# A change to a kernel

A Trainium2 kernel in Tile. Each change is traced through the code before it is run; then its result is given, and at the end why.

## The inputs

From the reference program:

~~~python
D_MODEL = 1024
BATCH = 1
SEQ = 2048
DEPTH = 2
CHUNK = 64
N_META = 16
Q_BLOCK = 128
HEAD_DIM = 64
SB_HEADS = 8
MLA_HEADS = 8
MLA_NOPE = 64
MLA_ROPE = 32
MLA_V = 64
MLA_Q_RANK = 256
MLA_KV_RANK = 256
ROPE_BASE = 10000.0
SWA_HEADS = 8
SWA_KV_HEADS = 2
WINDOW = 128
WINDOW_CHUNKS = WINDOW // CHUNK
BAND_BACK = WINDOW + CHUNK
FOX_HEADS = 8
FORGET_BIAS_INIT = 3.0
A_WIDTH = SB_HEADS * HEAD_DIM
B_WIDTH = MLA_HEADS * MLA_V
C_WIDTH = SWA_HEADS * HEAD_DIM
C_KV_WIDTH = SWA_KV_HEADS * HEAD_DIM
D_WIDTH = FOX_HEADS * HEAD_DIM
EVEN_WIDTH = A_WIDTH + B_WIDTH
ODD_WIDTH = C_WIDTH + D_WIDTH
EVEN_IN = 3 * A_WIDTH + MLA_Q_RANK + MLA_KV_RANK + MLA_ROPE + EVEN_WIDTH
ODD_IN = C_WIDTH + 2 * C_KV_WIDTH + 3 * D_WIDTH + FOX_HEADS + ODD_WIDTH
N_EVEN = (DEPTH + 1) // 2
N_ODD = DEPTH // 2
DN_ALPHA = (2 * DEPTH) ** 0.25
DN_BETA = (8 * DEPTH) ** -0.25
LN_EPS = 1e-5
RMS_EPS = 1e-6
NEG = -1e30
kernel_name = 'hybrid_chunk_causal_sb_mla_swa_fox'
def setup_inputs(seed: int = 0) -> dict:
    key = jax.random.key(seed)
    ks = jax.random.split(key, 15)
    nrm = lambda k, shape, scale: jax.random.normal(k, shape, jnp.float32) * scale
    return {
        'x': nrm(ks[0], (BATCH, SEQ, D_MODEL), 1.0),
        'meta_tokens': nrm(ks[1], (N_META, D_MODEL), 1.0),
        'w_in_even': nrm(ks[2], (N_EVEN, D_MODEL, EVEN_IN), D_MODEL ** -0.5),
        'g_cq': 1.0 + nrm(ks[3], (N_EVEN, MLA_Q_RANK), 0.02),
        'g_ckv': 1.0 + nrm(ks[4], (N_EVEN, MLA_KV_RANK), 0.02),
        'w_uq': nrm(ks[5], (N_EVEN, MLA_Q_RANK, MLA_HEADS * (MLA_NOPE + MLA_ROPE)), MLA_Q_RANK ** -0.5),
        'w_ukv': nrm(ks[6], (N_EVEN, MLA_KV_RANK, MLA_HEADS * (MLA_NOPE + MLA_V)), MLA_KV_RANK ** -0.5),
        'w_out_even': nrm(ks[7], (N_EVEN, EVEN_WIDTH, D_MODEL), DN_BETA * EVEN_WIDTH ** -0.5),
        'w_in_odd': nrm(ks[8], (N_ODD, D_MODEL, ODD_IN), D_MODEL ** -0.5),
        'b_forget': FORGET_BIAS_INIT + nrm(ks[9], (N_ODD, FOX_HEADS), 0.1),
        'sink_logits': nrm(ks[10], (N_ODD, SWA_HEADS), 0.5),
        'w_out_odd': nrm(ks[11], (N_ODD, ODD_WIDTH, D_MODEL), DN_BETA * ODD_WIDTH ** -0.5),
        'ln_gain': 1.0 + nrm(ks[12], (DEPTH, D_MODEL), 0.02),
        'ln_bias': nrm(ks[13], (DEPTH, D_MODEL), 0.02),
    }
def setup_inputs(seed=0):
    import zlib
    import numpy as np
    out = dict(_drawn_inputs(seed))
    spreads = {}
    factors = {'meta_tokens': 8.0,
     'g_cq': 8.0,
     'g_ckv': 8.0,
     'w_uq': 4.824,
     'w_ukv': 4.195,
     'b_forget': 64.0,
     'sink_logits': 24.509}
    for name, (base, spread) in spreads.items():
        noise = np.random.default_rng([zlib.crc32(name.encode()), seed]).standard_normal(out[name].shape)
        drawn = base * np.exp(spread * noise) if base else spread * noise
        out[name] = __import__('jax').numpy.asarray(drawn.astype(out[name].dtype))
    for name, factor in factors.items():
        out[name] = (out[name] * factor).astype(out[name].dtype)
    return out
~~~

## The kernel

This version passes the check below. Parts that the changes do not touch are left out, as marked.

~~~python
import heapq
from collections import deque
from contextlib import ExitStack
import numpy as np
import concourse.bass as bass
import concourse.tile as tile
from concourse import mybir
from concourse.bass_isa import ReduceOp
from concourse.masks import make_identity
F32 = mybir.dt.float32
F16 = mybir.dt.float16
BF16 = mybir.dt.bfloat16
# ... lines 13 to 17 left out
D = 1024
SEQ = 2048
META = 16
NT = SEQ + META
NTILE = SEQ // 128
NBLK = 4
NPAIR = 4
HD = 64
ROPE = 32
ALPHA = 4.0 ** 0.25
LN_EPS = 1e-5
RMS_EPS = 1e-6
TINY = 2.0 ** -20
# ... lines 31 to 37 stand in the diff
    return c0, (528 if t == 0 else 512)
# ... lines 39 to 66 left out
    def inv(self, s, mul=1.0):
        nc = self.nc
        r = self.scratch()
        nc.vector.tensor_scalar(
            r.bitcast(I32), s.bitcast(I32), -1.0, float(254 * 2 ** 23), ALU.mult, ALU.add
        )
        return self.scal(r, mul)
# ... lines 74 to 77 left out
    def scal(self, a, c):
        o = self.col()
        self.nc.vector.tensor_scalar(o, a, c, None, ALU.mult)
        return o
# ... lines 82 to 85 left out
class Flow:
# ... lines 87 to 90 left out
        self.load = dict.fromkeys("ADGS", 0.0)
# ... lines 92 to 99 stand in the diff
            self.kick(e)
    def kick(self, e):
        if self.q[e] and self.busy[e] <= self.t:
            _, _, ns, fn, then, lat = heapq.heappop(self.q[e])
            self.busy[e] = self.t + ns
            fn()
            def end():
# ... lines 107 to 112 left out
        end = self.t + ns
# ... lines 114 to 145 left out
    def get(self, fn, k=1):
        self.q.append((k, fn))
        self.pump()
    def free(self, k=1):
        self.used -= k
        self.pump()
# ... lines 152 to 158 left out
def act(n, ap=False, sb=False):
    return 0.834 * n + 50.0 + (93.0 if ap else 0.0) + (42.0 if sb else 0.0)
def dve(n):
# ... lines 162 to 167 stand in the diff
    with ExitStack() as ctx, tc.manual_schedule():
        K = Kern(tc, io, ctx)
        K.run(stop)
class Kern:
    def __init__(self, tc, io, ctx):
        self.tc, self.nc, self.io, self.ctx = tc, tc.nc, io, ctx
# ... lines 174 to 176 left out
        self.small = self.pool(ctx, "small", 8)
        self.ps = ctx.enter_context(tc.tile_pool(name="ps", bufs=2, space=PSUM))
        self.p2 = Pow2(nc, self.const, self.small)
# ... lines 180 to 186 left out
        self.half = c.tile([128, 1], F32, name="half")
# ... lines 188 to 193 stand in the diff
    def masks(self):
        nc = self.nc
        self.mask = {}
        for i, n in enumerate(("sb", "fox", "mla")):
            st = self.small.tile([128, 128], F32, name=f"mst{i}", tag="mst", bufs=1)
# ... lines 199 to 202 left out
    def pool(self, es, name, bufs=1, side="left"):
        return es.enter_context(self.tc.tile_pool(name=name, bufs=bufs, side=side, reuse_waits="tile"))
# ... lines 205 to 287 left out
        for ns in gen:
# ... lines 289 to 296 left out
    def poll(self, cond, fn, every=300.0):
        if cond():
            fn()
        else:
            self.f.at(every, lambda: self.poll(cond, fn, every))
    def psP(self):
        return self.ps.tile([128, 512], F32, name="psP", tag="P", bufs=2)
    def psS(self):
        return self.ps.tile([128, 512], F32, name="psS", tag="S", bufs=4)
    def psO(self):
        return self.ps.tile([128, 128], F32, name="psO", tag="O", bufs=2)
    def dma(self, out, in_, then=None, lat=DLAT, pr=None, eng=None):
        self.f.job("S", DMA, lambda: self.nc.sync.dma_start(out=out, in_=in_), then, pr, lat)
    def adma(self, out, in_, then=None, lat=DLAT, pr=None):
        self.f.job("A", 180.0, lambda: self.nc.scalar.dma_start(out=out, in_=in_), then, pr, lat)
    def pdma(self, out, in_, then=None, lat=DLAT, pr=None):
        self.f.job("G", 1050.0, lambda: self.nc.gpsimd.dma_start(out=out, in_=in_), then, pr, lat)
    def allreduce(self, m, then, pr=None):
        r = self.small.tile([128, 1], F32, name="amr", tag="amr")
        self.f.job("G", 400.0, lambda: self.nc.gpsimd.partition_all_reduce(r, m, 128, ReduceOp.absmax), lambda: then(r), pr)
    def absmax(self, out, src, axis, n, then, pr=None):
        self.f.job("D", dve(n), lambda: self.nc.vector.tensor_reduce(out, src, axis=axis, op=ALU.max, apply_absolute_value=True), then, pr)
    def split(self, src, s, hi, lo, n, then=None, pr=None):
# ... lines 320 to 322 left out
            lambda: f.job("D", dve(n), lambda: nc.vector.scalar_tensor_tensor(lo, src, s, hi, ALU.mult, ALU.subtract), then, pr), pr,
# ... lines 324 to 338 left out
            def fn():
                for j, st in enumerate(g.st):
                    nc.vector.tensor_reduce(mm[:, j:j + 1], st[:, :, :g.width], axis=AX.XY, op=ALU.max, apply_absolute_value=True)
                if k > 1:
                    nc.vector.tensor_reduce(mm[:, 0:1], mm[:, :k], axis=AX.X, op=ALU.max)
            f.job("D", k * dve(8 * g.width), fn, lambda: self.allreduce(mm[:, 0:1], lambda r: scale(g, r), f.t + LATE), f.t + LATE)
        def scale(g, r):
            def fn():
                g.s = self.p2.from_max(r)
            f.job("D", 250.0, fn, lambda: spl(g), f.t + LATE)
# ... lines 349 to 362 left out
    def group(self, src, width=128, norm=False):
        g = Bag()
        g.src = src if isinstance(src, list) else [src]
        g.width, g.norm, g.ready, g.nready = width, norm, False, False
        return g
    def maxnorm(self, parts, g, after=None):
        nc, f = self.nc, self.f
        mx = self.small.tile([128, 24], F32, name="nmx", tag="nmx", bufs=3)
# ... lines 371 to 378 left out
                e, ns, eng = "G", gps(k * n), nc.gpsimd
# ... lines 380 to 382 left out
            def fn():
                for kt in range(k):
                    nc.tensor.matmul(ps[:, :n], lhsT=self.ones, rhs=sq[:, kt, :n], start=kt == 0, stop=kt == k - 1)
# ... lines 386 to 392 left out
                    f.job("D", 100.0, lambda: nc.vector.tensor_reduce(mx[:, 23:24], mx[:, :len(parts)], axis=AX.X, op=ALU.max), root)
            f.job("D", dve(n), lambda: nc.vector.tensor_reduce(mx[:, i:i + 1], ps[:, :n], axis=AX.X, op=ALU.max), end)
        r = self.small.tile([128, 1], F32, name="nr", tag="nr")
        def root():
            f.job("G", 150.0, lambda: nc.gpsimd.tensor_tensor(r, mx[:, 23:24], self.half, ALU.pow), fin)
        def fin():
            def fn():
                g.nb = self.p2.mul(r, self.p2.inv(g.s), 1.02)
                g.nready = True
                if after:
                    after()
# ... lines 404 to 416 left out
    def mm3(self, out, kts, st, mv, n, cut=6):
# ... lines 418 to 426 left out
    def proj_T(self, wt, kts, col, mv, t, emit, width=128):
        for o, n in self.halves(t):
            yield from self.bank()
            ps = self.psP()
            hold = self.hold()
            yield from self.mm3(
                ps[:width, :n], kts, lambda kt, x: wt[x][:, kt, col:col + width],
                lambda kt, x: mv(x)[:, kt, o:o + n], n,
            )
            def end(hold=hold):
# ... lines 437 to 443 stand in the diff
        nc = self.nc
# ... lines 445 to 447 left out
        ps = self.psP()
        hold = self.hold()
# ... lines 450 to 468 left out
        yield acc
# ... lines 470 to 476 stand in the diff
        sc = lambda x: scale[64 * x:64 * x + 64] if ap else scale
        def emit(ps, o, n, end):
            pr = f.t - EARLY
            left = [2]
            hold = self.hold()
# ... lines 482 to 504 left out
    def late(self, blk, fn):
        b, self.blk = self.blk, blk
        fn()
        self.blk = b
    def q_block(self, wt, kts, col, mv, t, scale=QS):
# ... lines 510 to 513 left out
    def k_block(self, wt, kts, col, mv, t, scale=QS):
# ... lines 515 to 523 left out
        src = ps[:r, 0:128].rearrange("p (a b) -> p a b", b=64)
# ... lines 525 to 531 left out
        pr.V[u] = v
# ... lines 533 to 538 left out
    def vm_tile(self, pr):
# ... lines 540 to 542 left out
        def go():
            pr.VM = vm
            for j in range(8):
# ... lines 546 to 563 stand in the diff
            return [(SEQ, 0, True)]
# ... lines 565 to 582 left out
    def qk(self, ps, hd, u, spans, Q, KV, mask=None):
# ... lines 584 to 586 left out
        ns = 0.0
        first = True
# ... lines 589 to 603 left out
        end = c + w + (META if meta else 0)
# ... lines 605 to 615 left out
        e.it, e.pcol, e.hd, e.ch, e.first, e.last, e.done = it, pcol, hd, ch, first, last, done
# ... lines 617 to 620 left out
        e.pr = self.f.t
# ... lines 622 to 639 left out
        e.P, e.ready = P, True
# ... lines 641 to 645 left out
        p, it = e.p, e.it
# ... lines 647 to 651 left out
        p.nb = 2 * p.nt + (1 if p.hb else 0)
# ... lines 653 to 664 left out
                self.shl.get(lambda: self.pv_tile(p, self.hl.tile([128, 1152], F16, name="hl", tag="hl")))
# ... lines 666 to 679 left out
        for fn in p.wait:
# ... lines 681 to 683 left out
        it.hm = self.hl.tile([128, 1152], F16, name="hm", tag="hm", bufs=2)
        q, it.hmq = it.hmq, []
        for fn in q:
            fn()
    def pv_hi(self, e):
        nc, f, it, p = self.nc, self.f, e.it, e.p
# ... lines 690 to 704 left out
            def fn():
                if e.nt:
                    eng.tensor_tensor(t[:r, a + w:a + 2 * w], e.P[:r, e.pcol:e.pcol + w], t[:r, a:a + w], ALU.subtract)
                if e.meta:
                    eng.tensor_tensor(mb[:, :, 2 + e.hd, :], src, mb[:, :, e.hd, :], ALU.subtract)
# ... lines 710 to 719 left out
    def pv_tr(self, p):
        r = p.it.r
        p.p = self.pt.tile([128, 9, 128], F16, name="pt", tag="pt")
        p.ready = False
        self.mulq.append(p)
        def tr():
            self.nc.sync.dma_start_transpose(out=p.p[:, :p.nb, :r], in_=p.t[:r, :128 * p.nb])
        def got():
# ... lines 728 to 735 stand in the diff
            if it.po is None:
                if self.sO.full():
                    if not self.omul:
                        self.omul = True
                        self.sO.get(self.got_o)
# ... lines 741 to 751 left out
        nc, it, p, r = self.nc, x.it, x.p, x.it.r
# ... lines 753 to 768 left out
        it = Bag()
        it.u, it.r, it.pr = u, tile_cols(u)[1], pr
        it.po, it.hm, it.hmq, it.pack, it.lastpack = None, None, [], None, None
        it.t0 = self.f.t
        it.bias = self.lobias
# ... lines 774 to 779 left out
            f.job("G", gps(128), lambda: nc.gpsimd.tensor_tensor(t[:r, 1, :], m[:r], t[:r, 0, :], ALU.subtract),
                  lambda: f.at(SLACK, lambda: self.dma(self.io["mx"][c:c + r, pair], t[:r], done)))
        f.job("A", act(128, sb=True), lambda: nc.scalar.copy(t[:r, 0, :], m[:r]), lo)
    def sb_item(self, pr, u, done):
# ... lines 784 to 786 left out
        it = self.new_item(pr, u)
# ... lines 788 to 791 left out
            def fn():
                nc.vector.scalar_tensor_tensor(m[:r], it.po[:r], pr.fm[:r], pr.G[u][:r], ALU.mult, ALU.mult)
# ... lines 794 to 799 left out
        it.mix = mix
        for hd in range(2):
            prev = [None]
            left = [2] * (len(chs) - 1) + [1]
            def read(i, left=left):
                left[i] -= 1
                if not left[i]:
                    self.spc.free()
            for i, ch in enumerate(chs):
                n = ch[1] + (META if ch[2] else 0)
                while self.sS.full():
                    yield None
                self.sS.take()
# ... lines 813 to 819 stand in the diff
        r, pr = it.r, it.pr
# ... lines 821 to 823 left out
        def sig1():
            nc.scalar.activation(b[:r, 1:n + 1], ps[:r, :n], AF.Sigmoid, scale=pr.scn[:r])
# ... lines 826 to 841 left out
                f.job("D", dve(n), lambda: nc.vector.tensor_tensor(pc[:r, :n], ps[:r, :n], pc[:r, :n], ALU.mult), mulled, e.pr)
# ... lines 843 to 848 left out
    def sm_item(self, pr, u, mask, done):
        nc, f = self.nc, self.f
        while pr.VM is None:
# ... lines 852 to 858 stand in the diff
            while self.srow.full():
                yield None
            self.srow.take()
            row = self.rows.tile([128, NT], F32, name="srow", tag="srow")
            mx = self.small.tile([128, 8], F32, name="smx", tag="smx")
# ... lines 864 to 872 left out
            for i, ch in enumerate(chs):
# ... lines 874 to 880 left out
                def evac(ps=ps, n=n, o=o, j=j, sp=sp, row=row, mx=mx, hd=hd):
# ... lines 882 to 885 left out
                    else:
                        for x, (kb, ko, w, oo) in enumerate(sp):
                            nc.vector.tensor_tensor_reduce(
                                row[:r, o + oo:o + oo + w], ps[:r, oo:oo + w], pr.cum[kb][hd][:r, ko:ko + w],
                                1.0, -3e38, ALU.add, ALU.max, mx[:r, j + x:j + x + 1],
                            )
                def after(soft=soft):
                    self.sS.free()
                    soft.left -= 1
# ... lines 895 to 901 stand in the diff
                yield ns
    def sm_soft(self, it, hd, row, n, mx, nmx, es):
        nc, f, r = self.nc, self.f, it.r
        sc, nsc = it.pr.sc, it.pr.nsc
        pr = es[0].pr
        st = self.small.tile([128, 8], F32, name="smt", tag="smt")
        def fn():
            m = mx[:r, 0:1]
            if nmx > 1:
                nc.vector.tensor_reduce(st[:r, 0:1], mx[:r, :nmx], axis=AX.X, op=ALU.max)
# ... lines 912 to 937 stand in the diff
            def done():
# ... lines 939 to 944 left out
    def need(self, kb, qb):
        def fn(m):
            if m >= 16:
                return -1
            k = 4 * ((m - kb) // 4) + 3 if m >= kb else -1
            return max(k, m - qb)
        return fn
    def work_pools(self, es, tag, hl=3, pt=4, kp=5, vp=22, qp=2, gp=9):
        P = lambda n, b: self.pool(es, n + tag, b)
        self.hl = P("hl", hl)
        self.pt = P("pt", pt)
        self.mx = P("mx", 3)
        self.sg = P("sg", 2)
        self.kp = P("kp", kp)
        self.vp = P("vp", vp)
        self.qp = P("qp", qp)
        self.gp = P("gp", gp)
        self.shl, self.spt, self.shm = Slots(hl), Slots(pt), Slots(2)
    def load_x(self, es):
        nc, f, io = self.nc, self.f, self.io
        xp = self.pool(es, "xst", 1)
        st = [xp.tile([128, 8, blk_cols(t)[1]], F32, name=f"xst{t}") for t in range(NBLK)]
        mx = self.small.tile([128, 8], F32, name="xmx", tag="xmx", bufs=1)
# ... lines 968 to 976 left out
        def scale(r):
            def fn():
                self.sx = self.xn.s = self.p2.from_max(r)
            f.job("D", 250.0, fn, lambda: [spl(t) for t in range(NBLK)])
# ... lines 981 to 1001 left out
    def phase_sb(self):
        nc, io, f = self.nc, self.io, self.f
        es = ExitStack()
        hp = self.pool(es, "hT0", 1, "right")
        self.hT = [[hp.tile([128, 8, blk_cols(t)[1]], F16, name=f"h0_{x}_{t}") for t in range(NBLK)] for x in range(2)]
# ... lines 1007 to 1027 left out
        self.spc = Slots(3)
        def units(pr):
            g = pr.g
            def fn():
                pr.ug = self.p2.mul(self.sx, g["g"].s, QS)
                pr.uv = self.p2.mul(self.sx, g["v"].s, QS)
                pr.ugm = self.p2.mul(self.sx, g["m"].s, QS)
                pr.isg = self.p2.inv(pr.ug, QS)
                pr.isgm = self.p2.inv(pr.ugm, QS)
                self.ugm[pr.i] = pr.ugm
# ... lines 1038 to 1045 left out
            def fn():
                iqk = self.p2.inv(self.p2.mul(g["q"].s, g["k"].s))
                isx2 = self.p2.inv(self.p2.mul(self.sx, self.sx))
                pr.scp = self.p2.mul(iqk, isx2, 2.0 ** 50 * HD ** -0.5)
                pr.scn = self.p2.scal(pr.scp, -1.0)
# ... lines 1051 to 1099 left out
        A, P = [], []
# ... lines 1101 to 1119 left out
        nc, io, f = self.nc, self.io, self.f
# ... lines 1121 to 1134 left out
            def scale(r):
                def fn():
                    g.s = self.p2.from_max(r)
                f.job("D", 250.0, fn, spl)
# ... lines 1139 to 1151 left out
        p2, s = self.p2, [g.s for g in self.mg]
# ... lines 1153 to 1160 left out
    def cq_block(self, t, cqg, krg):
        nc, io, f = self.nc, self.io, self.f
        def tail(ps, pk, u, end):
# ... lines 1164 to 1192 left out
            def los():
                nc.vector.tensor_tensor(hl[:r, 512:1024], cn[:r, :512], hl[:r, 0:512], ALU.subtract)
                nc.vector.tensor_tensor(kb[:, :, 1, :], src, kb[:, :, 0, :], ALU.subtract)
            def tr():
                pt = self.pt.tile([128, 9, 128], F16, name="cpt", tag="pt")
                def got():
                    self.shl.free()
# ... lines 1200 to 1206 stand in the diff
            s3 = lambda: f.job("G", 300.0, root, s4, p)
# ... lines 1208 to 1216 left out
        def gen():
# ... lines 1218 to 1229 left out
            for u in self.tiles_of(t):
# ... lines 1231 to 1236 left out
                yield from self.proj_tok(
                    [(krg.w[0], 0, 64)], u, self.hmv(t), range(8),
                    lambda pk, end, u=u, box=box: tail(box[0][0], pk, u, lambda: [box[0][1](), end()]),
                )
            if t == 3:
                self.swst.free()
        return gen
# ... lines 1244 to 1250 stand in the diff
        qrp = self.pool(es, "qrp", 1)
        rp = self.pool(es, "rope", 1)
        k2p = self.pool(es, "k2p", 1)
        k2, kr3 = {}, {}
        for t in range(NBLK):
            c0, wd = blk_cols(t)
# ... lines 1257 to 1263 stand in the diff
        self.lobias = 0.0
# ... lines 1265 to 1267 left out
        for p in range(NPAIR):
            pr = Bag()
            pr.i = 4 + p
            pr.V, pr.G, pr.Q, pr.KV, pr.cum = {}, {}, {}, {}, None
            pr.VM = None
            pr.sc, pr.nsc = self.msc, self.mnsc
            pr.n = Bag()
            pr.n.s, pr.n.nready = self.mg[1].s, False
            pairs.append(pr)
# ... lines 1277 to 1283 stand in the diff
                f.at(80000, lambda: self.poll(lambda: self.wog.s is not None, lambda: self.wo_split(0)))
        for p, pr in enumerate(pairs):
            pr.fgready = False
# ... lines 1287 to 1312 left out
                f.job("G", 1200.0, lambda: nc.gpsimd.tensor_tensor(rq[0][:, :wd], rq[0][:, :wd], rq[1][:, :wd], ALU.add),
                      lambda: f.job("A", act(wd, sb=True), lambda: nc.scalar.copy(qr[t][0][:, :wd], rq[0][:, :wd]), lo))
            def lo():
                f.job("D", dve(wd), lambda: nc.vector.tensor_tensor(qr[t][1][:, :wd], rq[0][:, :wd], qr[t][0][:, :wd], ALU.subtract),
                      lambda: [fin(), hold()])
# ... lines 1318 to 1324 left out
                    f.job("D", dve(n), lambda: nc.vector.scalar_tensor_tensor(
                        rq[x][:, o:o + n], ps[:, :n], 2.0 ** -24, tb[x][:, o:o + n], ALU.mult, ALU.mult), got, f.t - EARLY)
                yield from self.proj_T(self.wq, kts, 512 + 256 * x + 64 * p, lambda y: cq[y][:, 0:2, :], t, ev)
        def pblock(p, t):
            pr = pairs[p]
            c0, wd = blk_cols(t)
            def gen():
# ... lines 1332 to 1334 left out
                load_cq(m + 1)
# ... lines 1336 to 1354 stand in the diff
                )
                pr.KV[t] = (ka, kb, None, k2a, k2b, kr3[t])
                qa, qb, q2a, q2b = [self.qp.tile([128, 528], F16, name=n, tag=n) for n in ("qa", "qb", "q2a", "q2b")]
                hold2 = self.hold()
                def q2r():
                    r0 = 64 * (p % 2)
                    def fn():
                        for x in range(2):
                            nc.vector.tensor_copy(q2a[64 + 32 * x:96 + 32 * x, :wd], qr[t][x][r0:r0 + 32, :wd])
                            nc.vector.tensor_copy(q2b[32 * x:32 + 32 * x, :wd], qr[t][x][r0 + 32:r0 + 64, :wd])
# ... lines 1365 to 1374 left out
                for u in self.tiles_of(t):
                    yield from self.proj_tok(
                        [(self.wk, 512 + 128 * p, 128)], u, lambda y: cq[y][:, 2:4, :], kts,
                        lambda ps, end, u=u: self.v_evac(ps, u, pr, end),
                    )
            return gen
        A, P = [], []
        for p in range(NPAIR):
            pr = pairs[p]
            for t in range(NBLK):
                A.append(self.ablock(
# ... lines 1386 to 1392 stand in the diff
        nc, io, f = self.nc, self.io, self.f
# ... lines 1394 to 1396 left out
        def one(kt):
            st = self.wst.tile([128, 8, 128], F32, name="wst", tag="wst").rearrange("p a b -> p (a b)")
            m = self.small.tile([128, 1], F32, name="amx", tag="amx")
            def scale(r):
                self.swst.free()
                def fn():
                    so[kt] = self.p2.from_max(r)
                    if len(so) == 8:
                        g.s = so
                f.job("D", 250.0, fn)
# ... lines 1407 to 1410 left out
        nc, io, f = self.nc, self.io, self.f
        g = self.wog
        sc = {}
# ... lines 1414 to 1434 left out
    def phase_out(self, layer):
        nc, io, f = self.nc, self.io, self.f
# ... lines 1437 to 1463 left out
        def load(i):
            c, r = tile_cols(tiles[i])
            xt = lp.tile([128, 1024], F32, name="xres", tag="xres")
            b = ld[i] = Bag()
            b.xt, b.ready = xt, 0
# ... lines 1469 to 1479 stand in the diff
            c, r = tile_cols(u)
            yield from self.until(lambda: i in ld and ld[i].ready == 2)
            mt, xt = ld[i].mt, ld[i].xt
            st = self.small.tile([128, 16], F32, name="bst", tag="bst")
            def half(ps, hf):
                sl = slice(512 * hf, 512 * hf + 512)
                def fn():
                    nc.vector.scalar_tensor_tensor(xt[:r, sl], ps[:r], g.iU[:r], xt[:r, sl], ALU.mult, ALU.add)
                    nc.vector.bn_stats(st[:r, 6 * hf:6 * hf + 6], xt[:r, sl])
                def after():
                    self.sP.free()
                    if hf == 1:
                        f.job("D", 250.0, stats, lambda: f.job("G", 150.0, root, norm))
                f.job("D", 2 * dve(520), fn, after)
# ... lines 1494 to 1506 left out
            def done(y):
# ... lines 1508 to 1512 left out
                hl = lp.tile([128, 2, 1024], F16, name="hhl", tag="hhl", bufs=2)
                t = tile_block(u)
# ... lines 1515 to 1527 stand in the diff
        self.stream(self.until(lambda: g.ready))
# ... lines 1529 to 1574 left out
    def phase_fox(self):
# ... lines 1576 to 1594 left out
        def units(pr):
            g = pr.g
# ... lines 1597 to 1606 stand in the diff
            def fn():
                pr.uqk = self.p2.mul(self.p2.mul(self.sh, g["q"].s, QS), self.p2.mul(self.sh, g["k"].s, QS), HD ** 0.5)
                pr.sc = self.p2.inv(pr.uqk)
                pr.nsc = self.p2.scal(pr.sc, -1.0)
            f.job("D", 400.0, fn, None, f.t - EARLY)
        def cums(pr, p, t):
            c0, wd = blk_cols(t)
            pr.cum[t] = []
            for hd in range(2):
# ... lines 1616 to 1622 stand in the diff
            pr = pairs[p]
            def gen():
# ... lines 1625 to 1635 left out
                for u in self.tiles_of(t):
                    def ev(ps, end, u=u):
                        r = tile_cols(u)[1]
                        if u == 16:
                            self.v_evac(ps, u, pr, end)
                            return
                        left = [2]
                        def half():
                            left[0] -= 1
# ... lines 1645 to 1651 stand in the diff
                    qk_units(pr)
                hold = self.hold()
                self.poll(lambda: self.cumready, lambda b=self.blk: self.late(b, lambda: [cums(pr, p, t), hold()]))
# ... lines 1655 to 1660 left out
        A, P = [], []
# ... lines 1662 to 1671 left out
    def phase_swa(self):
# ... lines 1673 to 1698 left out
        def units(pr):
            p, g = pr.p, pr.g
            bias = [bp.tile([128, 512], F32, name=f"bias{hd}", tag=f"bias{hd}") for hd in range(2)]
            def fn():
                pr.uqk = self.p2.mul(self.p2.mul(self.sh, g["q"].s, QS), self.p2.mul(self.sh, gk.s, QS), HD ** 0.5)
                pr.sc = self.p2.inv(pr.uqk)
# ... lines 1705 to 1714 stand in the diff
                    x = self.p2.scal(pr.uqk, 2.0 ** -(heads[hd] + 1))
                    nc.vector.scalar_tensor_tensor(bias[hd], tab[0], x, tab[1], ALU.mult, ALU.add)
                    pr.snk.append(self.p2.mul(sink[:, heads[hd]:heads[hd] + 1], pr.uqk))
            f.job("D", 2600.0, fn, lambda: self.poll(lambda: self.wog.s is not None, lambda: self.wo_split(1)) if p == 3 else None, f.t - EARLY)
        def pblock(p, t):
            pr = pairs[p]
            def gen():
# ... lines 1722 to 1733 left out
                yield from self.q_block(g["q"].w[0], range(8), 0, self.hmv(t), t)
# ... lines 1735 to 1741 stand in the diff
        for p in range(NPAIR):
            pr = pairs[p]
            for t in range(NBLK):
                A.append(self.ablock(self.tiles_of(t, False), lambda u, d, pr=pr: self.swa_item(pr, u, KV, sh, d)))
                P.append(pblock(p, t))
# ... lines 1747 to 1749 left out
    def swa_item(self, pr, u, KV, sh, done):
        nc, f = self.nc, self.f
        t = tile_block(u)
        nw = 256 if u < 15 else 128
# ... lines 1754 to 1760 stand in the diff
            kt = tile_block(u + i)
# ... lines 1762 to 1766 left out
        def head(hd, ps):
            row = self.rows.tile([128, 273], F32, name="wrow", tag="wrow")
            st = self.small.tile([128, 8], F32, name="smx", tag="smx")
            def sc():
                nc.vector.tensor_tensor_reduce(row[:, 0:nw], ps[:, 0:nw], pr.bias[hd][:, 0:nw], 1.0, -3e38, ALU.add, ALU.max, st[:, 0:1])
                mbias = pr.bias[hd][:, 256 + META * (15 - u):256 + META * (16 - u)]
                nc.vector.tensor_tensor_reduce(row[:, nw:n], ps[:, nw:n], mbias, 1.0, -3e38, ALU.add, ALU.max, st[:, 1:2])
                nc.vector.tensor_copy(row[:, n:n + 1], pr.snk[hd])
                nc.vector.tensor_copy(st[:, 2:3], pr.snk[hd])
# ... lines 1776 to 1790 stand in the diff
            def lo():
                d, g = dve(nw + 60), gps(nw + 60)
                eng, name, ns = (nc.vector, "D", d) if f.load["D"] + d < f.load["G"] + g else (nc.gpsimd, "G", g)
                def fn():
                    eng.tensor_tensor(hl[:, o + nw:o + 2 * nw], row[:, :nw], hl[:, o:o + nw], ALU.subtract)
                    eng.tensor_tensor(mb[:, :, 2 + hd, :], src, mb[:, :, hd, :], ALU.subtract)
                f.job(name, ns, fn, after, pri)
            def after():
                self.srow.free()
                left[0] -= 1
                if not left[0]:
                    self.spt.get(tr)
            f.job("A", act(nw, sb=True) + 80, hi, lo, pri)
# ... lines 1804 to 1810 stand in the diff
            def fn():
                for hd in range(2):
                    out = it.po[:, 64 * hd:64 * hd + 64]
                    for i in range(nt):
                        vt = sh.V[u + i]
                        a, b = 2 * nt * hd + i, 2 * nt * hd + nt + i
                        nc.tensor.matmul(out, lhsT=p[:, a, :], rhs=vt[:, hd, 0, :], start=i == 0 and hd == 0, stop=False)
                        nc.tensor.matmul(out, lhsT=p[:, a, :], rhs=vt[:, hd, 1, :], start=False, stop=False)
                        nc.tensor.matmul(out, lhsT=p[:, b, :], rhs=vt[:, hd, 0, :], start=False, stop=False)
                nc.tensor.matmul(it.po, lhsT=p[:, nb - 1, :], rhs=sh.VM, start=False, stop=True)
# ... lines 1821 to 1824 left out
        it.hl = self.hl.tile([128, 1152], F16, name="hl", tag="hl")
        for hd in range(2):
            while self.sS.full() or self.srow.full():
                yield None
            self.sS.take()
# ... lines 1830 to 1836 stand in the diff
    x = np.concatenate([f("meta_tokens"), f("x")[0]], 0)[::-1]
    A = {"xr": x}
# ... lines 1839 to 1916 left out
def kernel(**inputs):
# ... lines 1918 to 1920 left out
    A = _host(inputs)
# ... lines 1922 to 1932 left out
~~~

## The check

Each version is built for the chip and then run in the instruction-level simulator with its race detector on. The run must end, and the outputs must be finite and agree with the reference within bounds. A version can fail by a data race, a semaphore race, a deadlock, NaN or inf, wrong values, a read of memory that it has not written, or a refusal by the build. The simulator fills memory that was never written with NaN and refuses most reads of bytes that still belong to an earlier tile. Tile gives a tile its slot at its first write; tiles of one tag take their slots in the order in which the code first writes them, while other ready work may be reordered; a deadlock over slots is found when the kernel is built.

## Change 1, to the kernel above

~~~diff
--- before.py
+++ after.py
@@ -31,7 +31,8 @@
 BIG = 2.0 ** 100
 E15 = 2.0 ** 15
 QS = 2.0 ** -25
-LAT, DMA, DMAT, DLAT = 70.0, 650.0, 1240.0, 1700.0
+LAT = {"P": 190.0, "A": 145.0, "D": 140.0, "G": 65.0, "S": 0.0}
+DMA, DLAT = 560.0, 1850.0
 EARLY, LATE, XLOAD, SLACK = 3000.0, 20000.0, 4000.0, 1500.0
 def blk_cols(t):
     c0 = SEQ - 512 * (t + 1)
@@ -92,8 +93,9 @@
     def at(self, lag, fn):
         self.n += 1
         heapq.heappush(self.ev, (self.t + lag, self.n, fn))
-    def job(self, e, ns, fn, then=None, pr=None, lat=LAT):
+    def job(self, e, ns, fn, then=None, pr=None, lat=None):
         self.n += 1
+        lat = LAT[e] if lat is None else lat
         heapq.heappush(self.q[e], (self.t if pr is None else pr, self.n, ns, fn, then, lat))
         if e != "P":
             self.load[e] += ns
@@ -162,6 +164,8 @@
     return 1.042 * n + 69.0
 def gps(n):
     return 2.25 * n + 75.0
+def tr_ns(nb):
+    return 1230.0 if nb < 8 else 1300.0 if nb == 8 else 1410.0
 class Bag:
     pass
 def body(tc, io, stop=None):
@@ -188,6 +192,8 @@
         nc.vector.memset(self.half, 0.5)
         self.mhalf = c.tile([128, 1], F32, name="mhalf")
         nc.vector.memset(self.mhalf, -0.5)
+        self.alpha = c.tile([128, 1], F32, name="alpha")
+        nc.vector.memset(self.alpha, ALPHA)
         self.um = [None] * 8
         self.sS, self.sP, self.sO = Slots(4), Slots(2), Slots(2)
         self.pvq, self.trq, self.mulq = deque(), deque(), deque()
@@ -437,7 +443,7 @@
                 self.sP.free()
                 hold()
             blk = self.blk
-            self.f.at(LAT, lambda ps=ps, o=o, n=n, end=end: self.late(blk, lambda: emit(ps, o, n, end)))
+            self.f.at(LAT["P"], lambda ps=ps, o=o, n=n, end=end: self.late(blk, lambda: emit(ps, o, n, end)))
     def hmv(self, t):
         return lambda x: self.hT[x][t]
     def proj_tok(self, groups, u, mv, kts, emit, cut=12):
@@ -470,7 +476,7 @@
         def end():
             self.sP.free()
             hold()
-        self.f.at(LAT, lambda: emit(ps, end))
+        self.f.at(LAT["P"], lambda: emit(ps, end))
     def heads(self, wt, kts, col, mv, t, scale, his, los, extra=()):
         nc, f = self.nc, self.f
         ap = not isinstance(scale, float)
@@ -546,18 +552,16 @@
                 hd, part = j % 2, j // 4
                 self.adma(vm[16 * j:16 * j + 16, 64 * hd:64 * hd + 64], v[:META, hd, part, :], pr=f.t - EARLY)
         f.job("G", 200.0, lambda: nc.gpsimd.memset(vm, 0.0), go, f.t - EARLY)
-    def gate_exp(self, ps, r, col, isg, fq, out, end, first=None):
+    def gate(self, ps, r, col, hsg, end):
         nc, f = self.nc, self.f
         e = self.sg.tile([128, 256], F32, name="ge", tag="sg")
         g = self.gp.tile([128, 128], F32, name="g", tag="g")
         src = ps[:r, col:col + 128]
         p = f.t - EARLY
         def fn():
-            nc.vector.tensor_scalar(e[:r, :128], e[:r, :128], 1.0, 3e38, ALU.add, ALU.min)
-            nc.vector.reciprocal(e[:r, :128], e[:r, :128])
-            nc.vector.scalar_tensor_tensor(g[:r], src, fq[:r], e[:r, :128], ALU.mult, ALU.mult)
-        f.job("A", act(128, True), lambda: nc.scalar.activation(e[:r, :128], src, AF.Exp, scale=isg[:r]),
-              lambda: f.job("D", 3 * dve(110), fn, end, p), p)
+            nc.vector.scalar_tensor_tensor(g[:r], e[:r, :128], 1.0, src, ALU.add, ALU.mult)
+        f.job("A", act(128, True), lambda: nc.scalar.activation(e[:r, :128], src, AF.Tanh, scale=hsg[:r]),
+              lambda: f.job("D", dve(128), fn, end, p), p)
         return g
     def chunks(self, u):
         if u == 16:
@@ -728,8 +732,7 @@
             (self.shm if p.hb else self.shl).free()
             p.ready = True
             self.pump_mul()
-        ns = DMAT if p.nb > 2 else 700.0
-        self.f.job("S", ns, tr, got, p.pr, DLAT)
+        self.f.job("S", tr_ns(p.nb), tr, got, p.pr, DLAT)
     def pump_mul(self):
         while self.mulq and self.mulq[0].ready:
             it = self.mulq[0].it
@@ -813,7 +816,7 @@
                 ps = self.psS()
                 ns = self.qk(ps, hd, u, self.spans(ch), pr.Q[tile_block(u)], pr.KV, (self.mask["sb"], 128) if i == 0 else None)
                 e = self.pv(it, 0, hd, ch, i == 0, i == len(chs) - 1, None)
-                self.f.at(ns + LAT, lambda ps=ps, n=n, e=e, i=i, prev=prev, read=read: self.spc.get(lambda: self.sb_sig(ps, n, e, i, prev, read)))
+                self.f.at(ns + LAT["P"], lambda ps=ps, n=n, e=e, i=i, prev=prev, read=read: self.spc.get(lambda: self.sb_sig(ps, n, e, i, prev, read)))
                 yield ns
     def sb_sig(self, ps, n, e, i, prev, read):
         nc, f, it = self.nc, self.f, e.it
@@ -852,7 +855,8 @@
             yield None
         it = self.new_item(pr, u)
         r = it.r
-        it.rs = [None, None]
+        it.st = self.small.tile([128, 4], F32, name="ist", tag="ist")
+        it.sums = 2
         it.mix = lambda: self.sm_mix(it, pr, u, done)
         chs = self.chunks(u)
         for hd in range(2):
@@ -895,7 +899,7 @@
                     if not soft.left:
                         self.sm_soft(it, *soft.args)
                 es.append(self.pv(it, o, hd, ch, i == 0, i == len(chs) - 1, read))
-                f.at(ns + LAT, lambda n=n, evac=evac, after=after, e=es[-1], sp=sp: f.job("D", dve(n) + 70.0 * len(sp) - 10, evac, after, e.pr))
+                f.at(ns + LAT["P"], lambda n=n, evac=evac, after=after, e=es[-1], sp=sp: f.job("D", dve(n) + 70.0 * len(sp) - 10, evac, after, e.pr))
                 j += 1 if pr.cum is None else len(sp)
                 o += n
                 soft.args = (hd, row, o, mx, j, es)
@@ -912,26 +916,34 @@
                 m = st[:r, 0:1]
             nc.vector.tensor_scalar(st[:r, 1:2], m, nsc[:r], 10.0, ALU.mult, ALU.add)
         def ex():
-            nc.scalar.activation(row[:r, :n], row[:r, :n], AF.Exp, bias=st[:r, 1:2], scale=sc[:r], accum_out=st[:r, 2:3])
+            nc.scalar.activation(row[:r, :n], row[:r, :n], AF.Exp, bias=st[:r, 1:2], scale=sc[:r], accum_out=it.st[:r, hd:hd + 1])
         def after():
-            it.rs[hd] = st[:, 3:4]
-            f.job("D", 130.0, lambda: nc.vector.reciprocal(st[:r, 3:4], st[:r, 2:3]), None, pr)
+            self.sm_sum(it, pr)
             for e in es:
                 self.pv_ready(e, row)
         f.job("D", 200.0, fn, lambda: f.job("A", act(n, True, True) + 180, ex, after, pr), pr)
+    def sm_sum(self, it, pr):
+        nc, r = self.nc, it.r
+        it.sums -= 1
+        if it.sums:
+            return
+        def fn():
+            nc.vector.reciprocal(it.st[:r, 2:4], it.st[:r, 0:2])
+            nc.vector.tensor_scalar(it.st[:r, 2:4], it.st[:r, 2:4], it.pr.fq[:r], None, ALU.mult)
+        self.f.job("D", 270.0, fn, None, pr)
     def sm_mix(self, it, pr, u, done):
         nc, f, r = self.nc, self.f, it.r
         m = self.mx.tile([128, 128], F32, name="mixed", tag="mixed")
         def fn():
             for hd in range(2):
                 sl = slice(64 * hd, 64 * hd + 64)
-                nc.vector.scalar_tensor_tensor(m[:r, sl], it.po[:r, sl], it.rs[hd][:r], pr.G[u][:r, sl], ALU.mult, ALU.mult)
+                nc.vector.scalar_tensor_tensor(m[:r, sl], it.po[:r, sl], it.st[:r, 2 + hd:3 + hd], pr.G[u][:r, sl], ALU.mult, ALU.mult)
         def after():
             self.sO.free()
             self.store_mixed(m, u, pr.i, None)
             if done:
                 done()
-        f.job("D", 2 * dve(64), fn, after, it.t0)
+        f.job("D", 360.0, fn, after, it.t0)
     def ablock(self, tiles, item):
         def gen(n):
             left = [len(tiles)]
@@ -1200,7 +1212,7 @@
                     for x in range(2):
                         self.dma(io["cqT"][x][:, :, c:c + r], pt[:, 4 * x:4 * x + 4, :r])
                     self.dma(io["krT"][:, c:c + r], pt[:64, 8, :r], self.spt.free)
-                f.job("S", DMAT, lambda: nc.sync.dma_start_transpose(out=pt[:, :, :r], in_=hl[:r, :]), got, p, DLAT)
+                f.job("S", tr_ns(9), lambda: nc.sync.dma_start_transpose(out=pt[:, :, :r], in_=hl[:r, :]), got, p, DLAT)
             s6 = lambda: f.job("D", dve(512) + dve(64), los, lambda: self.spt.get(tr), p)
             s5 = lambda: f.job("A", act(600, sb=True), his, s6, p)
             s4 = lambda: f.job("D", 2 * dve(310), norm, lambda: [end(), s5()], p)
@@ -1244,7 +1256,8 @@
     def phase_mla(self):
         nc, io, f = self.nc, self.io, self.f
         es = ExitStack()
-        self.work_pools(es, "m", gp=2)
+        KB, QB = 5, 2
+        self.work_pools(es, "m", gp=QB, kp=KB, qp=QB, hl=5, pt=5)
         self.rows = self.pool(es, "rowm", 3)
         self.srow = Slots(3)
         cqp = self.pool(es, "cqp", 2)
@@ -1257,7 +1270,7 @@
             kr3[t] = k2p.tile([128, wd], F16, name=f"kr3{t}")
             for r0 in (0, 64):
                 self.dma(kr3[t][r0:r0 + 32, :], io["krT"][32:64, c0:c0 + wd])
-            for y in range(2 if t == 0 else 1):
+            for y in range(2 if t < KB - 4 else 1):
                 a, b = k2[t, y] = [k2p.tile([128, wd], F16, name=f"k2{n}{t}{y}") for n in "ab"]
                 for dst in (a[64:96], a[96:128], b[0:32], b[32:64]):
                     self.dma(dst, io["krT"][0:32, c0:c0 + wd])
@@ -1277,7 +1290,7 @@
         def unit(p, pr):
             bv = self.p2.scal(pr.n.nb, 16.0)
             self.um[4 + p], fm = self.mix_units(bv, self.bgm[p], self.muv, self.ugm[p])
-            pr.fg = self.p2.scal(fm, E15)
+            pr.fq = self.p2.scal(fm, E15)
             pr.fgready = True
             if p == 3:
                 f.at(30000, lambda: self.wo_absmax(0))
@@ -1336,19 +1349,15 @@
                 g = self.gp.tile([128, 4, 128], F32, name="gl4", tag="gl4")
                 gm = self.gp.tile([16, 128], F32, name="glm", tag="glm", bufs=1) if t == 0 else None
                 hold = self.hold()
-                def scale():
-                    f.job("G", gps(512), lambda: nc.gpsimd.tensor_scalar(g, g, pr.fg, None, ALU.mult), hold)
-                    if gm is not None:
-                        f.job("G", gps(128), lambda: nc.gpsimd.tensor_scalar(gm, gm, pr.fg[:16], None, ALU.mult))
                 if t == 0:
                     self.dma(gm, io["gm"][p, SEQ:NT, :])
                     pr.G[16] = gm
                 self.dma(g, io["gm"][p, c0:c0 + 512, :].rearrange("(a b) d -> b a d", b=128),
-                         lambda: self.poll(lambda: pr.fgready, scale))
+                         lambda: self.poll(lambda: pr.fgready, hold))
                 for i in range(4):
                     pr.G[15 - 4 * t - i] = g[:, 3 - i, :]
                 ka, kb = [self.kp.tile([128, 528], F16, name=n, tag=n) for n in ("ka", "kb")]
-                k2a, k2b = k2[(t, p % 2) if t == 0 else (t, 0)]
+                k2a, k2b = k2[(t, p % 2) if t < KB - 4 else (t, 0)]
                 yield from self.heads(
                     self.wk, kts, 128 * p, lambda y: cq[y][:, 2:4, :], t, self.fk,
                     (ka[0:64], kb[64:128]), (k2a[0:64], k2b[64:128]), ((ka[64:128], ka[0:64]), (kb[0:64], kb[64:128])),
@@ -1386,7 +1395,7 @@
                     self.tiles_of(t), lambda u, d, pr=pr: self.sm_item(pr, u, None if u == 16 else (self.mask["mla"], 64), d),
                 ))
                 P.append(pblock(p, t))
-        self.drive(A, P, self.need(5, 2))
+        self.drive(A, P, self.need(KB, QB))
         f.flush()
         es.close()
     def wo_absmax(self, layer):
@@ -1469,11 +1478,11 @@
             def got():
                 b.ready += 1
             def scale():
-                f.job("G", 1200.0, lambda: nc.gpsimd.tensor_scalar(xt[:r], xt[:r], ALPHA, None, ALU.mult), got)
+                f.job("G", gps(1024), lambda: nc.gpsimd.tensor_tensor(xt[:r], xt[:r], self.alpha[:r].to_broadcast([r, 1024]), ALU.mult), got)
             self.dma(xt[:r], io["xr" if layer == 0 else "h1"][c:c + r, :], scale, 3000.0)
             def loadm():
                 mt = b.mt = mp.tile([128, 16, 128], F16, name="mt", tag="mt")
-                f.job("S", 2200.0, lambda: nc.sync.dma_start_transpose(out=mt[:, :, :r], in_=io["mx"][c:c + r].rearrange("c a b d -> c (a b d)")), got, None, DLAT)
+                f.job("S", 2900.0, lambda: nc.sync.dma_start_transpose(out=mt[:, :, :r], in_=io["mx"][c:c + r].rearrange("c a b d -> c (a b d)")), got, None, DLAT)
             smt.get(loadm)
         def tile_gen(i):
             u = tiles[i]
@@ -1515,13 +1524,13 @@
                 o = c - blk_cols(t)[0]
                 def tr():
                     for x in range(2):
-                        f.job("S", DMAT, lambda x=x: nc.sync.dma_start_transpose(out=self.hT[x][t][:, :, o:o + r], in_=hl[:r, x, :]))
+                        f.job("S", tr_ns(9), lambda x=x: nc.sync.dma_start_transpose(out=self.hT[x][t][:, :, o:o + r], in_=hl[:r, x, :]))
                 self.split(y[:r], self.sh[:r], hl[:r, 0, :], hl[:r, 1, :], 1024, tr)
             for hf in range(2):
                 yield from self.bank()
                 ps = self.psP()
                 yield from self.mm3(ps[:r], range(8), lambda kt, x: mt[:, 2 * kt + x, :r], lambda kt, x: g.w[x][:, kt, 512 * hf:512 * hf + 512], 512)
-                f.at(LAT, lambda ps=ps, hf=hf: half(ps, hf))
+                f.at(LAT["P"], lambda ps=ps, hf=hf: half(ps, hf))
             smt.free()
         for i in range(len(tiles)):
             sxt.get(lambda i=i: load(i))
@@ -1597,10 +1606,10 @@
             def fn():
                 ug = self.p2.mul(self.sh, g["g"].s, QS)
                 uv = self.p2.mul(self.sh, g["v"].s, QS)
-                pr.nisg = self.p2.scal(self.p2.inv(ug, QS), -1.0)
+                pr.hsg = self.p2.inv(ug, QS / 2)
                 b = [self.p2.mul(self.nh, g[n].nb) for n in "vg"]
                 self.um[pr.i], fm = self.mix_units(b[0], b[1], uv, ug)
-                pr.fq = self.p2.scal(fm, QS * E15)
+                pr.fq = self.p2.scal(fm, QS * E15 / 2)
             f.job("D", 1000.0, fn, None, f.t - EARLY)
         def qk_units(pr):
             g = pr.g
@@ -1616,7 +1625,7 @@
                 cm = cmp_.tile([128, 528], F32, name=f"cm{hd}", tag=f"cm{hd}")
                 hold = self.hold()
                 def scale(cm=cm, hold=hold):
-                    f.job("G", 1200.0, lambda: nc.gpsimd.tensor_scalar(cm[:, :wd], cm[:, :wd], pr.uqk, None, ALU.mult), hold)
+                    f.job("G", gps(wd), lambda: nc.gpsimd.tensor_tensor(cm[:, :wd], cm[:, :wd], pr.uqk.to_broadcast([128, wd]), ALU.mult), hold)
                 self.dma(cm[:, :wd], io["cum"][2 * p + hd:2 * p + hd + 1, c0:c0 + wd].to_broadcast([128, wd]), scale)
                 pr.cum[t].append(cm)
         def pblock(p, t):
@@ -1645,7 +1654,7 @@
                             if not left[0]:
                                 end()
                         self.v_evac(ps, u, pr, half)
-                        pr.G[u] = self.gate_exp(ps, r, 128, pr.nisg, pr.fq, pr.G, half)
+                        pr.G[u] = self.gate(ps, r, 128, pr.hsg, half)
                     yield from self.proj_tok([(g[n].w[0], 0, 128) for n in ("vg" if u < 16 else "v")], u, self.hmv(t), range(8), ev)
                 yield from self.until(lambda: g["k"].ready and g["q"].ready)
                 if t == 0:
@@ -1705,10 +1714,10 @@
                 pr.nsc = self.p2.scal(pr.sc, -1.0)
                 ug = self.p2.mul(self.sh, g["g"].s, QS)
                 uv = self.p2.mul(self.sh, gv.s, QS)
-                pr.nisg = self.p2.scal(self.p2.inv(ug, QS), -1.0)
+                pr.hsg = self.p2.inv(ug, QS / 2)
                 b = [self.p2.mul(self.nh, x.nb) for x in (gv, g["g"])]
                 self.um[p], fm = self.mix_units(b[0], b[1], uv, ug)
-                pr.fq = self.p2.scal(fm, QS * E15)
+                pr.fq = self.p2.scal(fm, QS * E15 / 2)
                 heads = (p, 4 + p)
                 pr.bias, pr.snk = bias, []
                 for hd in range(2):
@@ -1735,7 +1744,7 @@
                 pr.Q[t] = self.q
                 for u in self.tiles_of(t, False):
                     def ev(ps, end, u=u):
-                        pr.G[u] = self.gate_exp(ps, 128, 0, pr.nisg, pr.fq, pr.G, end)
+                        pr.G[u] = self.gate(ps, 128, 0, pr.hsg, end)
                     yield from self.proj_tok([(g["g"].w[0], 0, 128)], u, self.hmv(t), range(8), ev)
             return gen
         A, P = [], []
@@ -1754,7 +1763,8 @@
         nt = nw // 128
         n = nw + META
         it = Bag()
-        it.r, it.rs, it.t0 = 128, [None, None], f.t
+        it.r, it.sums, it.t0, it.pr = 128, 2, f.t, pr
+        it.st = self.small.tile([128, 4], F32, name="ist", tag="ist")
         pri = f.t
         spans = []
         for i in range(nt):
@@ -1776,15 +1786,14 @@
                 nc.vector.tensor_reduce(st[:, 3:4], st[:, 0:3], axis=AX.X, op=ALU.max)
                 nc.vector.tensor_scalar(st[:, 4:5], st[:, 3:4], pr.nsc, 10.0, ALU.mult, ALU.add)
             def ex():
-                nc.scalar.activation(row[:, :n + 1], row[:, :n + 1], AF.Exp, bias=st[:, 4:5], scale=pr.sc, accum_out=st[:, 5:6])
-            f.job("D", dve(n) + 500, sc, lambda: [self.sS.free(), f.job("A", act(n, True, True) + 180, ex, lambda: parts(hd, row, st), pri)], pri)
+                nc.scalar.activation(row[:, :n + 1], row[:, :n + 1], AF.Exp, bias=st[:, 4:5], scale=pr.sc, accum_out=it.st[:, hd:hd + 1])
+            f.job("D", dve(n) + 690, sc, lambda: [self.sS.free(), f.job("A", act(n, True, True) + 180, ex, lambda: parts(hd, row, st), pri)], pri)
         def parts(hd, row, st):
             o = 2 * nw * hd
             hl = it.hl
             mb = hl[:, 4 * nw:4 * nw + 128].rearrange("p (c s k) -> p c s k", c=2, s=4)
             src = row[:, nw:n].unsqueeze(1).to_broadcast([128, 2, META])
-            it.rs[hd] = st[:, 6:7]
-            f.job("D", 130.0, lambda: nc.vector.reciprocal(st[:, 6:7], st[:, 5:6]), None, pri)
+            self.sm_sum(it, pri)
             def hi():
                 nc.scalar.copy(hl[:, o:o + nw], row[:, :nw])
                 nc.scalar.copy(mb[:, :, hd, :], src)
@@ -1804,7 +1813,7 @@
         def tr():
             nb = 4 * nt + 1
             p = self.pt.tile([128, 9, 128], F16, name="pt", tag="pt")
-            f.job("S", DMAT, lambda: nc.sync.dma_start_transpose(out=p[:, :nb, :], in_=it.hl[:, :128 * nb]),
+            f.job("S", tr_ns(nb), lambda: nc.sync.dma_start_transpose(out=p[:, :nb, :], in_=it.hl[:, :128 * nb]),
                   lambda: [self.shl.free(), self.sO.get(lambda: mult(p, nb))], pri, DLAT)
         def mult(p, nb):
             it.po = self.psO()
@@ -1830,7 +1839,7 @@
             self.srow.take()
             ps = self.psS()
             ns = self.qk(ps, hd, u, spans, pr.Q[t], KV)
-            f.at(ns + LAT, lambda hd=hd, ps=ps: head(hd, ps))
+            f.at(ns + LAT["P"], lambda hd=hd, ps=ps: head(hd, ps))
             yield ns
 def _host(inputs):
     f = lambda n: np.asarray(inputs[n], dtype=np.float32)
~~~

### Trace

1. The hunks, in order.
 - Constants: `LAT` becomes a per-engine dict, `DMAT` goes, and `DMA` and `DLAT` change.
 - `Flow.job`: default `lat=None`, looked up as `LAT[e]`.
 - `tr_ns(nb)` added.
 - New const tile `alpha`, [128,1] F32.
 - Three `f.at(LAT["P"]...)` hunks.
 - `gate_exp` becomes `gate` (tags `sg` and `g`, one PSUM source).
 - `pv_tr`: cost only.
 - `sm_item`, `sm_soft`, `sm_sum`, `sm_mix`: new tag `ist`, [128,4], in `small`.
 - `phase_mla`: `hl=5, pt=5`, `KB, QB = 5, 2`, `pr.fg` renamed `pr.fq`, pool-engine gate scaling removed.
 - `phase_out`: the multiply by `ALPHA` becomes a broadcast `tensor_tensor`.
 - Fox and SWA: `pr.hsg`, halved `pr.fq`, broadcast multiply of `cm`.
 - `swa_item`: `it.st`, `it.pr`, `it.sums`.

2. `LAT` as a dict. Can any printed caller still add it to a float? `f.at(ns + LAT["P"]...)` stands at the sb, softmax and SWA sites, and `proj_T`, `proj_tok` and `phase_out` use `LAT["P"]`. `job` accepts "P", "A", "D", "G" and "S", all five of which are keys. Explicit `lat` values such as `DLAT` bypass the lookup. The printed uses of `DMAT` (`pv_tr`, `cq_block`, `phase_out`, `swa_item`) are all replaced. Unprinted lines cannot be checked.

3. Gate algebra. The old form is `src * fq / (1 + exp(-src*isg))`, with `nisg = -inv(ug, QS)`. The new form takes `Tanh` with scale `inv(ug, QS / 2)`, which is half of `isg`, then `(e + 1.0) * src`. Since sigmoid(x) = (1 + tanh(x/2))/2, a factor 1/2 is owed. `pr.fq = scal(fm, QS * E15 / 2)` supplies it in both fox and SWA. For x = 0: old gives src*fq/2, new gives src*1*(fq/2). For large positive x: old gives src*fq, new gives src*2*(fq/2). For large negative x the tanh is -1 and the result near 0, with an absolute error of rounding size. Tanh cannot overflow, so the lost `min 3e38` clamp has nothing to guard. The Trainium skill page "ScalarE: Activation LUTs" places tanh in the same set as exp.

4. Is `fq` now applied exactly once? `g` no longer contains it. `sm_sum` computes `reciprocal(it.st[:r, 2:4], it.st[:r, 0:2])` and multiplies by `it.pr.fq[:r]`. `sm_mix` uses `it.st[:r, 2 + hd:3 + hd]`, columns 2 and 3 for heads 0 and 1. The product is po * (fq/sum) * g, once. The MLA gate comes from `io["gm"]`; it was multiplied by `pr.fg = scal(fm, E15)` and now `pr.fq` holds that same value without the half. The MLA gate is not the tanh kind, so no half is owed. `gm` for tile 16 was scaled by `pr.fg[:16]`; `it.r` is the row count there and `fq[:r]` covers it.

5. Who writes `it.st` before it is read? Head 0: `accum_out=it.st[:r, 0:1]`; head 1: column 1. `sums` starts at 2; the first call gives 1 and returns, the second gives 0 and queues the reciprocal. Both calls occur in the completion callback of their own `ex`, so both accumulators are traced before `fn`. In SWA `parts` is the callback of `ex`, `it.r` is 128 and `it.pr = pr`. `new_item` sets `it.pr` for the others. The two-column multiply takes a [P,1] pointer scalar, legal on VectorE.

6. Could `sm_mix` be traced ahead of `sm_sum`? The mix has priority `it.t0`, not later than `es[0].pr`, so a waiting sum would lose. But the mix is queued only after hi and lo parts, a transpose (1230 ns plus 1850 ns) and the PV matmuls. The sum is queued before `pv_ready` is called, at the item's own old priority, so only D work older than it can precede. Overtaking would need a D backlog of several microseconds of older work. The printed timings point against it.

7. Slots of `ist`. The pool `small` has 8 buffers. A tile lives from the first exp of an item to its mix. Formerly `smt` lived until the mix with two tiles per item, giving four items in eight slots; `smt` now ends at the exp's bias read and `ist` admits eight items. With `hl=5`, `pt=5`, three rows and two O banks, an MLA item with two heads takes several packs in its long rows. Holding more than eight items between exp and mix would need very short items in every slot at once. The item capacity doubled while hl and pt grew by 2 and 1, so that growth is covered.

8. Is MLA's `pr.fq` set in time? `hold` is released by `poll(lambda: pr.fgready, hold)`, issued after the g DMA, and `pr.fq` is assigned one line before `pr.fgready = True`. The block stays held until then. The `gm` load carries no hold of its own, but it precedes the g DMA on the same job queue, and Tile orders the DMA against the read by VectorE.

9. `KB - 4` is 1, so `t < 1` equals the former `t == 0` in both places: `k2[0,0]`, `k2[0,1]`, and `k2[t,0]` for t = 1 to 3. `need(KB, QB)` is `need(5, 2)`. These are identical to before.

10. Space in MLA. `hl` adds 2 × 2304 = 4608 bytes and `pt` adds 1 × 2304, in all 6912 bytes per partition. Many resident tiles of this phase (rope tables, `cq`, output weights) stand in lines left out, so the total cannot be formed. This stays a residual risk. `Slots(hl)` and `Slots(pt)` follow the same numbers, so guards match buffers. `hm` keeps `bufs=2` and `Slots(2)`.

11. Broadcast operands. `self.alpha[:r].to_broadcast([r, 1024])` is a [r,1] operand with step 0, in SBUF, and GpSimd reads it with xt in place at the same positions. `alpha` is memset whole at setup. `pr.uqk.to_broadcast([128, wd])` covers `cm[:, :wd]`; `pr.uqk` is a [128,1] column written by `qk_units`, and `cums` already used it as a scalar. No PSUM operand reaches GpSimd.

12. PSUM and VectorE rules. `gate` has one SBUF and one PSUM input; `sm_mix` has `it.po` in PSUM, with the gate and scalar in SBUF. The Trainium skill's PSUM page allows one PSUM tensor input. The callback `end` frees the bank only after the D job that reads `src`. `sg` with two buffers matches the two P banks that bound open gates.

13. The cost figures reorder tracing and, through `f.load`, can also change whether a `lo` subtraction runs on `nc.vector` or `nc.gpsimd`. The reads and writes remain guarded by `Slots` and callbacks, and Tile adds the waits. The riskiest new access is the two-column read of `it.st` in `sm_sum`, closed by `it.sums -= 1` with its early return. No printed line leads to a failure; what remains is unseen MLA space and a reordered schedule. The forecast is a pass.

Verdict before the run: it passes the check (chance of passing: 77 in 100).

### Result

The version passed the check.

## Why change 1 passed

A near version deadlocked:

~~~text
DeadlockException: Deadlock detected!
Tile gl4_21275 (needed by I-21304, InstDMACopy from kernel.py::315) is waiting for a slot of tag 'gl4' (without tag= or offset=, a tile's tag is its name) of pool 'gpm' (bufs=2); all of that tag's slots are held by gl4_20793, gl4_20963.
If the tiles on a line above must be live at the same time, raise bufs= for their tag or give some of them another tag.
  line 1937, in kernel: with tile.TileContext(nc) as tc:
~~~

From that version to this one:

~~~diff
--- before.py
+++ after.py
@@ -1257,5 +1257,6 @@
         nc, io, f = self.nc, self.io, self.f
         es = ExitStack()
-        self.work_pools(es, "m", gp=2, qp=3, kp=6)
+        KB, QB = 5, 2
+        self.work_pools(es, "m", gp=QB, kp=KB, qp=QB, hl=5, pt=5)
         self.rows = self.pool(es, "rowm", 3)
         self.srow = Slots(3)
@@ -1270,5 +1271,5 @@
             for r0 in (0, 64):
                 self.dma(kr3[t][r0:r0 + 32, :], io["krT"][32:64, c0:c0 + wd])
-            for y in range(2 if t == 0 else 1):
+            for y in range(2 if t < KB - 4 else 1):
                 a, b = k2[t, y] = [k2p.tile([128, wd], F16, name=f"k2{n}{t}{y}") for n in "ab"]
                 for dst in (a[64:96], a[96:128], b[0:32], b[32:64]):
@@ -1357,5 +1358,5 @@
                     pr.G[15 - 4 * t - i] = g[:, 3 - i, :]
                 ka, kb = [self.kp.tile([128, 528], F16, name=n, tag=n) for n in ("ka", "kb")]
-                k2a, k2b = k2[(t, p % 2) if t == 0 else (t, 0)]
+                k2a, k2b = k2[(t, p % 2) if t < KB - 4 else (t, 0)]
                 yield from self.heads(
                     self.wk, kts, 128 * p, lambda y: cq[y][:, 2:4, :], t, self.fk,
@@ -1395,5 +1396,5 @@
                 ))
                 P.append(pblock(p, t))
-        self.drive(A, P, self.need(6, 3))
+        self.drive(A, P, self.need(KB, QB))
         f.flush()
         es.close()
~~~

The riskiest place is the depth agreement in `phase_mla`. Each `pblock` creates a `gl4` tile from `self.gp`. `sm_mix` reads it as `pr.G[u]` until the attention block is finished. `need(kb, qb)` returns `max(k, m - qb)`, the block that must be finished before block m is projected.

In this version `gp=QB` and `self.need(KB, QB)` both use 2. For block 2, m - qb = 0, so block 0 must be done, and the third `gl4` finds a slot whose readers are already issued.

The near version had `gp=2` with `self.need(6, 3)`. For block 2 that gives max(-1, -1) = -1, no wait at all. A third `gl4` load can therefore be issued while two tiles still have reads to come. Its message shows this: a DMA needs `gl4`, bufs=2, both slots held by `gl4_20793` and `gl4_20963`. The DMA is likely the `nc.sync.dma_start` for `g`, with later transposes that the old readers need queued behind it. That chain is not printed.

The rule comes from the code and the message: where `tc.manual_schedule()` fixes the order and work that the old readers need is queued behind the new tile's write, look-ahead, counted in tiles, may not exceed the slots of any tag that each block's projection fills and its attention work reads. Elsewhere, `hl=5, pt=5` also set `Slots(hl)` and `Slots(pt)`, and `fq` is applied once, in `sm_sum`.

On a chip. No chip run of this version is shown, and a pass in the simulator leaves that open.

The trace in hindsight. The forecast was right. Step 9 came nearest the deciding point: it found `need(5, 2)` unchanged, but never set its 2 against the two `gl4` slots of `gp`, nor ran block 2. Steps 3 to 5 soundly closed the gate factor, the single use of `fq` and the writers of `it.st`. Step 10 rests on left-out lines for the space total, and its own count, 4608 + 2304 = 6912 bytes, holds. Step 7's bound on live `ist` tiles and step 6's order of sum and mix lean on likelihood. The result settles the doubts on space, `ist` slots and the reordered schedule for this build in the checker only.

To carry over. When a change touches pool depths or a look-ahead such as `need(kb, qb)`, compare the look-ahead with the `bufs` of every tag that a block's projection allocates and attention work, its own or a later block's, releases, running the first block that needs a reused slot.
